# A change to a kernel

A Trainium2 kernel in Tile for eight cores. Each change is traced through the code before it is run; then its result is given, and at the end why.

## The inputs

From the reference program:

~~~python
D_MODEL = 1024
BATCH = 1
SEQ = 256
DEPTH = 2
GRID_W = 64
CTX_LEN = 256
N_MOD = 9
D_FF = 2816
GLA_HEADS = 4
GLA_DK = 64
GLA_DV = 128
GLA_GATE_RANK = 16
GLA_TAU = 16.0
GLA_CHUNK = 64
FOURIER_GROUPS = 4
FOURIER_CH = 128
MLA_HEADS = 8
MLA_NOPE = 64
MLA_ROPE = 32
MLA_V = 64
MLA_Q_RANK = 384
MLA_KV_RANK = 256
ROPE_BASE = 10000.0
Q_BLOCK = 128
N_BRANCH = 3
BRANCH_W = 512
EPS = 1e-6
IN_SPLIT = (
    ('gla_q', GLA_HEADS * GLA_DK),
    ('gla_k', GLA_HEADS * GLA_DK),
    ('gla_v', GLA_HEADS * GLA_DV),
    ('gla_g', GLA_HEADS * GLA_DV),
    ('gla_a_f', GLA_GATE_RANK),
    ('gla_a_b', GLA_GATE_RANK),
    ('fourier', FOURIER_GROUPS * FOURIER_CH),
    ('mla_cq', MLA_Q_RANK),
    ('mla_ckv', MLA_KV_RANK),
    ('mla_kr', MLA_ROPE),
    ('gates', N_BRANCH * D_MODEL),
)
D_IN = sum(s for _, s in IN_SPLIT)
kernel_name = 'hybrid_gla_fnet_mla_macaron'
_drawn_inputs = setup_float32
def setup_float32(seed: int = 0) -> dict:
    key = jax.random.key(0)
    ks = jax.random.split(key, 21)
    L, D = DEPTH, D_MODEL
    def nrm(k, shape, scale=1.0):
        return scale * jax.random.normal(k, shape, jnp.float32)
    return {
        'x': nrm(ks[0], (BATCH, SEQ, D)),
        'c': nrm(ks[1], (BATCH, D)),
        'ctx': nrm(ks[2], (BATCH, CTX_LEN, D)),
        'c_ctx': nrm(ks[3], (D,)),
        'w_mod': nrm(ks[4], (L, D, N_MOD * D), 0.5 * D ** -0.5),
        'b_mod': nrm(ks[5], (L, N_MOD * D), 0.01),
        'norm_pre': 1.0 + nrm(ks[6], (L, 3, D), 0.02),
        'norm_post': 1.0 + nrm(ks[7], (L, 3, D), 0.02),
        'ffn_w_gate': nrm(ks[8], (L, 2, D, D_FF), D ** -0.5),
        'ffn_w_up': nrm(ks[9], (L, 2, D, D_FF), D ** -0.5),
        'ffn_w_down': nrm(ks[10], (L, 2, D_FF, D), D_FF ** -0.5),
        'w_in': nrm(ks[11], (L, D, D_IN), D ** -0.5),
        'gla_w_decay': nrm(ks[12], (L, 2, GLA_GATE_RANK, GLA_HEADS * GLA_DK), GLA_GATE_RANK ** -0.5),
        'gla_b_decay': nrm(ks[13], (L, 2, GLA_HEADS * GLA_DK), 0.01),
        'gla_norm': 1.0 + nrm(ks[14], (L, GLA_DV), 0.02),
        'mla_q_norm': 1.0 + nrm(ks[15], (L, MLA_Q_RANK), 0.02),
        'mla_w_uq': nrm(ks[16], (L, MLA_Q_RANK, MLA_HEADS * (MLA_NOPE + MLA_ROPE)), MLA_Q_RANK ** -0.5),
        'mla_kv_norm': 1.0 + nrm(ks[17], (L, MLA_KV_RANK), 0.02),
        'mla_w_ukv': nrm(ks[18], (L, MLA_KV_RANK, MLA_HEADS * (MLA_NOPE + MLA_V)), MLA_KV_RANK ** -0.5),
        'w_branch': nrm(ks[19], (L, N_BRANCH, BRANCH_W, D), BRANCH_W ** -0.5),
        'w_out': nrm(ks[20], (L, D, D), D ** -0.5),
    }
def setup_float32(seed=0):
    import zlib
    import numpy as np
    out = dict(_drawn_inputs(seed))
    spreads = {}
    factors = {'b_mod': 2.719,
     'norm_pre': 3.586,
     'norm_post': 5.411,
     'gla_b_decay': 8.0,
     'gla_norm': 8.0,
     'mla_q_norm': 8.0,
     'mla_kv_norm': 8.0}
    for name, (base, spread) in spreads.items():
        noise = np.random.default_rng([zlib.crc32(name.encode()), seed]).standard_normal(out[name].shape)
        drawn = base * np.exp(spread * noise) if base else spread * noise
        out[name] = jnp.asarray(drawn.astype(out[name].dtype))
    for name, factor in factors.items():
        out[name] = (out[name] * factor).astype(out[name].dtype)
    return out
def setup_inputs():
    return {k: jnp.asarray(v).astype(jnp.bfloat16) for k, v in setup_float32(0).items()}
~~~

## The kernel

This version passes the check below. Parts that the changes do not touch are left out, as marked.

~~~python
import math
import numpy as np
import ml_dtypes
import concourse.bass as bass
from concourse import mybir
bf = mybir.dt.bfloat16
f32 = mybir.dt.float32
hf = mybir.dt.float16
AF = mybir.ActivationFunctionType
OP = mybir.AluOpType
AX = mybir.AxisListType
G8 = [list(range(8))]
EPS = 1e-6
CTX, LAT = 0, 1
# ... lines 15 to 30 left out
def _tables():
# ... lines 32 to 46 left out
    same = (s // 64) == (t // 64)
    so, to = s % 64, t % 64
# ... lines 49 to 84 left out
    const = np.concatenate(parts, 1).astype(np.float16)
# ... lines 86 to 90 left out
def kernel(tc, ins, outs):
    nc = tc.nc
    cols, const_np, own_np, cc_np = _tables()
    const_d = nc.inline_tensor(const_np, name="k_const")
    own_d = nc.inline_tensor(own_np, name="k_own")
    cc_d = nc.inline_tensor(cc_np, name="k_cc")
    out_ap = outs[0]
    if len(out_ap.shape) == 3:
        out_ap = out_ap[0]
    pid = nc.sync.partition_id()
    hd = pid // 2
    hp = pid % 2
    hq = (pid + 1) % 2
    oth = hd * 128 + hq * 64
    import contextlib
    with contextlib.ExitStack() as es:
        cp = es.enter_context(tc.sbuf_pool(name="cp", bufs=1))
        wp = es.enter_context(tc.sbuf_pool(name="wp", bufs=1))
        ap = es.enter_context(tc.sbuf_pool(name="ap", bufs=2))
        pp = es.enter_context(tc.psum_pool(name="pp", bufs=8))
        def ps(dt=f32):
            return pp.tile([128, 512] if dt == f32 else [128, 1024], dt, name="ps", tag="ps")
        K = cp.tile([128, const_np.shape[1]], hf, name="K")
# ... lines 114 to 120 stand in the diff
            nc.gpsimd.memset(epst[:, i:i + 1], d * EPS)
            epsb[d] = epst[:, i:i + 1]
        def sigmoid(t, clamp, src):
            nc.vector.tensor_scalar(clamp, src, -40.0, None, OP.max)
# ... lines 125 to 127 left out
        after = [None]
        def ld(out, in_):
            i = nc.sync.dma_start(out=out, in_=in_)
            if after[0] is not None:
                tc.add_manual_dep(i.ins, after[0].ins.name, mybir.DependencyInfo(mybir.DependencyClass.Sync, mybir.DependencyReason.DATA), reason="load pacing")
# ... lines 133 to 139 stand in the diff
            u = wp.tile([128, 8, 352], bf, name="wu", tag="wu", bufs=2)
# ... lines 141 to 164 stand in the diff
            nc.gpsimd.memset(wdec[:], 0.0)
# ... lines 166 to 228 stand in the diff
        identb = cp.tile([128, 128], bf, name="identb")
        nc.vector.tensor_copy(identb[:], ident)
        sgc = cp.tile([128, 4], f32, name="sgc")
        sigmoid(sgc[:, 0:2], sgc[:, 2:4], cvec[:])
        silc = cp.tile([128, 2], hf, name="silc")
        nc.vector.tensor_tensor(silc[:], sgc[:, 0:2], cvec[:], OP.mult)
# ... lines 235 to 248 left out
        def vectors(l):
            p2 = ps(bf)
            nc.tensor.transpose(p2[:, 0:120], vec1[l][:], identb[0:120, 0:120])
            nc.vector.tensor_scalar(v1[l][:, 0:48], p2[:, 0:48], 32.0, None, OP.mult)
            nc.vector.tensor_copy(v1[l][:, 48:120], p2[:, 48:120])
        def modulation(l, j, w):
            p = ps()
            for i in range(24):
                nc.tensor.matmul(p[:, 2 * i:2 * i + 2], lhsT=w[:, i * 128:(i + 1) * 128], rhs=silc[:], start=True, stop=True)
            ms = ap.tile([128, 48], f32, name="ms", tag="ms", bufs=2)
            cpy = nc.vector.tensor_copy(ms[:], p[:, 0:48])
            ma = ap.tile([128, 8, 48], f32, name="ma", tag="ma", bufs=1)
            allgather(ma[:], ms[:], "R p f -> S p R f")
            mb = cp.tile([128, 3, 8, 2], f32, name=f"mb{l}{j}")
            mf = mb[:].rearrange("p a b c -> p (a b c)")
            nc.vector.tensor_reduce(mf, ma[:].rearrange("p r f -> p f r"), axis=AX.X, op=OP.add)
            bb = v1[l][:, 48 + 24 * j:72 + 24 * j].unsqueeze(2).to_broadcast([128, 24, 2])
            nc.vector.tensor_tensor(mb[:].rearrange("p a b c -> p (a b) c"), mb[:].rearrange("p a b c -> p (a b) c"), bb, OP.add)
            A = cp.tile([128, 8, 2], f32, name=f"A{l}{j}")
            Gt = cp.tile([128, 8, 2], f32, name=f"G{l}{j}")
            pre = v1[l][:, 8 * j:8 * j + 8].unsqueeze(2).to_broadcast([128, 8, 2])
            post = v1[l][:, 24 + 8 * j:32 + 8 * j].unsqueeze(2).to_broadcast([128, 8, 2])
            nc.vector.scalar_tensor_tensor(A[:], mb[:, 1], 1.0, pre, OP.add, OP.mult)
            nc.vector.scalar_tensor_tensor(Gt[:], mb[:, 2], 1.0 if j == 1 else 0.5, post, OP.mult, OP.mult)
            def bc(a):
                return a.unsqueeze(2).to_broadcast([128, 8, 32])
            return lambda s: (bc(A[:, :, s]), bc(mb[:, 0, :, s]), bc(Gt[:, :, s])), cpy
# ... lines 276 to 285 left out
        X = []
        for s in range(2):
            X.append(cp.tile([128, 8, 32], f32, name=f"X{s}"))
        p = ps(bf)
        for k in range(8):
            nc.tensor.transpose(p[:, k * 64:k * 64 + 64], xin[:, k * 128:(k + 1) * 128], identb[0:64, 0:64])
# ... lines 292 to 294 left out
        def pre_norm(s, coef):
            A, B, _ = coef(s)
            sq = ap.tile([128, 8, 32], bf, name="sq", tag="sq", bufs=2)
            nc.scalar.activation(sq[:], X[s][:], AF.Square)
            u = ap.tile([128, 8, 32], f32, name="u", tag="u", bufs=2)
            nc.vector.tensor_tensor(u[:], X[s][:], A, OP.mult)
            yield 0, 0.5, False
            r = rsq([sq[:, k] for k in range(8)], 1024, 32)
            nc.vector.tensor_tensor(u[:], u[:], bk(r, 8), OP.mult)
            h = ap.tile([128, 8, 32], hf, name="h", tag="h", bufs=3)
# ... lines 305 to 311 stand in the diff
            _, _, Gc = coef(s)
            p = ps()
            for r in range(8):
                nc.tensor.matmul(p[:, 0:256], lhsT=scale_m, rhs=rv[:, r].rearrange("p k t -> p (k t)"), start=(r == 0), stop=(r == 7))
            pv = p[:, 0:256].rearrange("p (k t) -> p k t", k=8)
            sq = ap.tile([128, 8, 32], bf, name="sq", tag="sq", bufs=2)
            nc.scalar.activation(sq[:], pv, AF.Square)
            u = ap.tile([128, 8, 32], f32, name="u", tag="u", bufs=2)
            nc.vector.tensor_tensor(u[:], pv, Gc, OP.mult)
            yield 0.9, 0.5, False
            r = rsq([sq[:, k] for k in range(8)], 1024, 32)
            nc.vector.tensor_tensor(u[:], u[:], bk(r, 8), OP.mult)
            nc.vector.tensor_tensor(X[s][:], X[s][:], u[:], OP.add)
        def scatter_y(s, lhs_list):
            ys = ap.tile([128, 8, 8, 32], hf, name="ys", tag="ys", bufs=2)
            for d2 in range(4):
                p = ps()
# ... lines 329 to 335 stand in the diff
                    if e == 0:
                        nc.vector.tensor_copy(ov[:, e], pv[:, e])
                    else:
                        nc.scalar.copy(ov[:, e], pv[:, e])
                yield 0.22 * len(mm), 0, True
# ... lines 341 to 365 stand in the diff
                nc.vector.scalar_tensor_tensor(t[0:m], t[0:m], 1.0 / 16, g, OP.mult, OP.mult)
                sg.append(t)
# ... lines 368 to 381 stand in the diff
                m = 128 if t < 5 else 96
                for k in range(8):
                    nc.tensor.matmul(p[0:m, t * 32:t * 32 + 32], lhsT=wc[:, k, t * 128:t * 128 + m], rhs=h[:, k, :], start=(k == 0), stop=(k == 7))
            pv = p[:, 0:192].rearrange("p (t n) -> p t n", t=6)
            t5 = ap.tile([97, 32], hf, name="t5", tag="t5", bufs=2)
            nc.gpsimd.memset(t5[96:97, :], 1.0)
            nc.vector.tensor_tensor(t5[0:96, :], pv[0:96, 5, :], town[:, s], OP.mult)
            sq = ap.tile([128, 5, 32], bf, name="sqc", tag="sqc", bufs=2)
            nc.scalar.activation(sq[:], pv[:, 0:5], AF.Square)
# ... lines 391 to 397 stand in the diff
                nv = nrmv[l][:, lo:hi].unsqueeze(2).to_broadcast([128, hi - lo, 32])
# ... lines 399 to 424 stand in the diff
            for t in range(2):
# ... lines 426 to 432 stand in the diff
            for tt in range(2):
                for t in range(2):
                    nc.tensor.matmul(p[:, tt * 64:tt * 64 + 64], lhsT=cK[:, t, tt * 128:(tt + 1) * 128], rhs=wukv[:, t, 64:128], start=(t == 0), stop=(t == 1))
            nc.scalar.copy(vS[:], p[:, 0:128].rearrange("p (a b) -> p a b", a=2))
            return kT, vS
        def mla(l, s, cA, wuq, kvs, dst):
# ... lines 439 to 445 stand in the diff
            scale = 96 ** -0.5
            pT = ap.tile([128, 4, 256], hf, name="pT", tag="pT", bufs=1)
            Ps = []
            for qt in range(2):
                p = ps()
                for i, (kT, _) in enumerate(kvs):
                    nc.tensor.matmul(p[:, i * 256:(i + 1) * 256], lhsT=qT[:, qt * 128:(qt + 1) * 128], rhs=kT[:], start=True, stop=True)
                mx = ap.tile([128, 4], f32, name="mx", tag="mx", bufs=4)
                nc.vector.reduce_max(mx[:, 0:1], p[:, 0:nk], axis=AX.X)
                nc.vector.tensor_scalar(mx[:, 1:2], mx[:, 0:1], -scale, None, OP.mult)
                P = ap.tile([128, 512], hf, name="P", tag="P", bufs=2)
                nc.scalar.activation(P[:, 0:nk], p[:, 0:nk], AF.Exp, bias=mx[:, 1:2], scale=scale, accum_out=mx[:, 2:3])
                nc.vector.reciprocal(mx[:, 3:4], mx[:, 2:3])
                nc.vector.tensor_scalar(P[:, 0:nk], P[:, 0:nk], mx[:, 3:4], None, OP.mult)
                Ps.append(P)
# ... lines 461 to 471 left out
        def fourier(hA, wz):
            p = ztile(hA, wz, 448)
            xT = ap.tile([128, 256], hf, name="xT", tag="xT", bufs=1)
            nc.scalar.copy(xT[:], p[:, 0:256])
            yield 0.88, 0.6, False
            p = ps()
            for tt in range(2):
                nc.tensor.matmul(p[:, tt * 128:(tt + 1) * 128], lhsT=xT[:, tt * 128:(tt + 1) * 128], rhs=ccK[:], start=True, stop=True)
            a = ap.tile([128, 2, 128], hf, name="fa", tag="fa", bufs=1)
            nc.scalar.copy(a[:], p[:, 0:256].rearrange("p (a b) -> p a b", a=2))
            yield 0.12, 0.6, False
            p = ps()
            i = 0
            for tt in range(2):
                for c, nm in ((0, "Cn"), (64, "Sn")):
                    nc.tensor.matmul(p[0:64, 0:256], lhsT=a[:, tt, c:c + 64], rhs=kt(f"{nm}{tt}"), start=(i == 0), stop=(i == 3))
# ... lines 488 to 509 stand in the diff
            nc.scalar.copy(vT[:], pvt[:, 0:256])
            yield 0.88, 0, True
            tg = None
            if want_out:
                pg = ztile(hA, wz, 384, 64)
                tg = ap.tile([64, 256], hf, name="tg", tag="tg", bufs=2)
                tq = ap.tile([64, 256], f32, name="tq", tag="tq", bufs=1)
                sigmoid(tg[:], tq[:], pg[0:64, 0:256])
                nc.vector.tensor_tensor(tg[:], tg[:], pg[0:64, 0:256], OP.mult)
                yield 0.88, 0, True
            pv = ps(hf)
            for tt in range(2):
                nc.tensor.transpose(pv[:, tt * 128:(tt + 1) * 128], vT[:, tt * 128:(tt + 1) * 128], ident)
            v = ap.tile([128, 2, 128], hf, name="v", tag="v", bufs=2)
            nc.vector.tensor_copy(v[:], pv[:, 0:256].rearrange("p (a b) -> p a b", a=2))
# ... lines 525 to 531 stand in the diff
                lg = nc.tensor.matmul(p[:, tt * 128:(tt + 1) * 128], lhsT=aT[:, tt * 128:(tt + 1) * 128], rhs=wdec[:], start=True, stop=True)
            e = ap.tile([128, 256], f32, name="ge", tag="ge", bufs=1)
            nc.scalar.activation(e[:], p[:, 0:256], AF.Abs)
            nc.scalar.activation(e[:], e[:], AF.Exp, scale=-1.0)
            nc.scalar.activation(e[:], e[:], AF.Ln, bias=1.0)
            la = ap.tile([128, 2, 128], bf, name="la", tag="la", bufs=2)
            nc.vector.scalar_tensor_tensor(la[:].rearrange("p a b -> p (a b)"), p[:, 0:256], 0.0, e[:], OP.min, OP.subtract)
            return la, lg
        def gla_state(s, la, kS, qS, v, st, want_out):
            pE = ps()
            for tt in range(2):
                nc.tensor.matmul(pE[0:64, tt * 128:(tt + 1) * 128], lhsT=la[:, tt, 0:64], rhs=kt("triF"), start=True, stop=True)
                nc.tensor.matmul(pE[64:128, tt * 128:(tt + 1) * 128], lhsT=la[:, tt, 64:128], rhs=kt("triB"), start=True, stop=True)
            for tt in range(2):
                nc.tensor.matmul(pE[0:64, 256:261], lhsT=la[:, tt, 0:64], rhs=kt(f"pairF{tt}"), start=(tt == 0), stop=(tt == 1))
# ... lines 547 to 622 left out
            to = ap.tile([64, 256], f32, name="to", tag="to", bufs=1)
# ... lines 624 to 627 left out
        def gates(hA, wz):
            r = []
            for b in range(3):
                pg = ztile(hA, wz, 576 + b * 128)
                c = ap.tile([128, 256], f32, name="th", tag="th", bufs=2)
                tg = ap.tile([128, 256], hf, name="tgt", tag="tgt", bufs=3)
                sigmoid(tg[:], c[:], pg[:, 0:256])
                r.append(tg)
                yield 0.88, 0, True
            return r
        def merge(s, gts, acA, bA, wbac, wbb, wo):
            m = None
            for b in (1, 0, 2):
                tg = gts[b]
                pb = ps()
                for r in range(8):
                    if b == 0:
                        a, x = wbac[0:64, r, :], acA[0:64, r, :]
                    elif b == 1:
                        a, x = wbb[:, r, :], bA[:, r, :]
                    else:
                        a, x = wbac[64:128, r, :], acA[64:128, r, :]
                    nc.tensor.matmul(pb[:, 0:256], lhsT=a, rhs=x, start=(r == 0), stop=(r == 7))
                t = ap.tile([128, 256], hf, name="mt", tag="mt", bufs=2)
                nc.vector.tensor_tensor(t[:], tg[:], pb[:, 0:256], OP.mult)
                yield 0.88, (0.9 if b == 2 else 0), False
                if m is not None:
                    o = ap.tile([128, 256], hf, name=f"mo{b}", tag=f"mo{b}", bufs=1)
                    nc.vector.tensor_tensor(o[:], m[:], t[:], OP.add)
                    m = o
                else:
# ... lines 659 to 725 stand in the diff
                st = None
                if s == LAT:
                    yield from need(("st", l))
                    st = shared["st", l]
                st, qq, at, sb = yield from gla_state(s, la, kS, qS, v, st, out)
                if s == CTX:
                    shared["st", l] = st
                if not out:
                    return
# ... lines 735 to 769 stand in the diff
            i = min(now, key=lambda i: (bulk[i], i)) if now else min(cand, key=lambda i: ready[i])
            try:
                r = next(gens[i])
            except StopIteration:
                live[i] = False
                blocked = [False, False]
                continue
            if r is None:
                blocked[i] = True
                continue
# ... lines 780 to 785 stand in the diff
        for k in range(8):
            nc.tensor.transpose(po[0:32, k * 128:(k + 1) * 128], xo[:, k, :], identb[:])
        xt = cp.tile([32, 1024], bf, name="xt")
        nc.vector.tensor_copy(xt[:], po[0:32, :])
        xall = wp.tile([32, 8, 1024], bf, name="xall", tag="wz", bufs=1)
# ... lines 791 to 794 left out
~~~

## The check

Each version is built for the chip and then run in the instruction-level simulator with its race detector on. The run must end, and the outputs must be finite and agree with the reference within bounds. A version can fail by a data race, a semaphore race, a deadlock, NaN or inf, wrong values, a read of memory that it has not written, or a refusal by the build. The simulator fills memory that was never written with NaN and refuses most reads of bytes that still belong to an earlier tile. Tile gives a tile its slot at its first write; tiles of one tag take their slots in the order in which the code first writes them, while other ready work may be reordered; a deadlock over slots is found when the kernel is built. The race detector takes semaphore waits and drains, with what follows from them, as order. Queue order serves between TensorE's matmuls and transposes, except in the row-tile case below; on another engine it does not order a compute instruction's write after an earlier compute instruction's read, whatever the distance. It also counts as data races, when nothing orders them, two engines on one PSUM bank and 32-partition quadrant, reads included; two matmuls from different row tiles of one tiling mode into one bank and quadrant; and two Pool instructions in which different Q7 cores both read or both write the same 16 partitions, the cores being counted from each operand's start partition. A wait on an engine's compute instruction covers its earlier compute instructions. Most reads of SBUF or PSUM bytes last written under another tensor's name are refused, padding included.

## Change 1, to the kernel above

~~~diff
--- before.py
+++ after.py
@@ -114,7 +114,6 @@
         def kt(name, r=128):
             a, w = cols[name]
             return K[0:r, a:a + w]
-        nc.scalar.preload_act_table_set("natural_log_exp_and_others")
         epst = cp.tile([128, 4], f32, name="epst")
         epsb = {}
         for i, d in enumerate((1024, 384, 256, 128)):
@@ -133,7 +132,9 @@
             return i
         def load_mod(l, j):
             t = wp.tile([128, 3072], bf, name="wm", tag="wm", bufs=3)
-            ld(t[:], ins["w_mod"][l, :, j * 3072:(j + 1) * 3072])
+            for q2 in range(2):
+                ld(t[:, q2 * 1536:(q2 + 1) * 1536], ins["w_mod"][l, :, j * 3072 + q2 * 1536:j * 3072 + (q2 + 1) * 1536])
+                yield 1.15
             return t
         def load_gu(l, j):
             g = wp.tile([128, 8, 352], bf, name="wg", tag="wg", bufs=2)
@@ -141,24 +142,31 @@
             for nm, t in (("ffn_w_gate", g), ("ffn_w_up", u)):
                 for q2 in range(2):
                     ld(t[:, 4 * q2:4 * q2 + 4], ins[nm][l, j, 512 * q2:512 * q2 + 512].rearrange("(k p) f -> p k f", p=128))
+                    yield 1.08
             return g, u
         def load_d(l, j):
             d = wp.tile([128, 3, 1024], bf, name="wd", tag="wd", bufs=2)
-            ld(d[:, 0:2], ins["ffn_w_down"][l, j, 0:256].rearrange("(k p) f -> p k f", p=128))
-            ld(d[0:96, 2], ins["ffn_w_down"][l, j, 256:352])
+            for i in range(3):
+                m = min(128, 352 - 128 * i)
+                ld(d[0:m, i], ins["ffn_w_down"][l, j, 128 * i:128 * i + m])
+                yield 0.72
             return d
         def load_c(l):
             W = ins["w_in"][l].rearrange("(k p) f -> p k f", p=128)
             wc = wp.tile([128, 8, 736], bf, name="wc", tag="wc", bufs=1)
-            for q2 in range(2):
-                sl = slice(4 * q2, 4 * q2 + 4)
+            for q2 in range(4):
+                sl = slice(2 * q2, 2 * q2 + 2)
                 ld(wc[:, sl, 0:672], W[:, sl, 2080:2752])
+                yield 0.96
             ld(wc[:, :, 704:736], W[:, :, 1536:1568])
-            rot_o = wc[:, :, 672:704].rearrange("p k (a b c) -> p k a b c", a=2, b=2)
-            rot_i = wc[:, :, 640:672].rearrange("p k (a b c) -> p k a b c", a=2, b=2)
-            for b in range(2):
-                for a in range(2):
-                    nc.gpsimd.tensor_copy(rot_o[:, :, a, b], rot_i[:, :, a, 1 - b])
+            yield 0.36
+            def rot():
+                rot_o = wc[:, :, 672:704].rearrange("p k (a b c) -> p k a b c", a=2, b=2)
+                rot_i = wc[:, :, 640:672].rearrange("p k (a b c) -> p k a b c", a=2, b=2)
+                for b in range(2):
+                    for a in range(2):
+                        nc.gpsimd.tensor_copy(rot_o[:, :, a, b], rot_i[:, :, a, 1 - b])
+            later.append(rot)
             return wc
         def load_small(l):
             wdec = wp.tile([33, 128], bf, name="wdec", tag="wdec", bufs=2)
@@ -166,63 +174,143 @@
             for dr in range(2):
                 ld(wdec[16 * dr:16 * dr + 16, 64 * dr:64 * dr + 64], ins["gla_w_decay"][l, dr, :, bass.ds(hd * 64, 64)])
                 ld(wdec[32:33, 64 * dr:64 * dr + 64], ins["gla_b_decay"][l, dr:dr + 1, bass.ds(hd * 64, 64)])
+            yield 1.0
             wuq = wp.tile([128, 3, 128], bf, name="wuq", tag="wuq", bufs=2)
             ld(wuq[:, :, 0:96], ins["mla_w_uq"][l].rearrange("(k p) f -> p k f", p=128))
-            ro = wuq[:, :, 96:128].rearrange("p k (a b c) -> p k a b c", a=2, b=2)
-            ri = wuq[:, :, 64:96].rearrange("p k (a b c) -> p k a b c", a=2, b=2)
-            for b in range(2):
-                for a in range(2):
-                    nc.gpsimd.tensor_copy(ro[:, :, a, b], ri[:, :, a, 1 - b])
+            def rot():
+                ro = wuq[:, :, 96:128].rearrange("p k (a b c) -> p k a b c", a=2, b=2)
+                ri = wuq[:, :, 64:96].rearrange("p k (a b c) -> p k a b c", a=2, b=2)
+                for b in range(2):
+                    for a in range(2):
+                        nc.gpsimd.tensor_copy(ro[:, :, a, b], ri[:, :, a, 1 - b])
+            later.append(rot)
             wukv = wp.tile([128, 2, 128], bf, name="wukv", tag="wukv", bufs=2)
             ld(wukv[:], ins["mla_w_ukv"][l].rearrange("(k p) f -> p k f", p=128))
+            yield 0.8
             return wdec, wuq, wukv
         def load_z(l):
             W = ins["w_in"][l].rearrange("(k p) f -> p k f", p=128)
             wz = wp.tile([128, 8, 960], bf, name="wz", tag="wz", bufs=1)
+            def dup(a, b):
+                later.append(lambda: nc.gpsimd.tensor_copy(wz[:, :, a:a + 64], wz[:, :, b:b + 64]))
             ld(wz[:, :, 128:192], W[:, :, bass.ds(hd * 64 + 256, 64)])
+            dup(192, 128)
+            yield 0.73
             ld(wz[:, :, 256:320], W[:, :, bass.ds(pid * 64 + 512, 64)])
+            yield 0.73
             ld(wz[:, :, 320:384], W[:, :, bass.ds(oth + 512, 64)])
+            yield 0.73
             ld(wz[:, :, 0:64], W[:, :, bass.ds(hd * 64, 64)])
-            nc.gpsimd.tensor_copy(wz[:, :, 192:256], wz[:, :, 128:192])
-            nc.gpsimd.tensor_copy(wz[:, :, 64:128], wz[:, :, 0:64])
-            ld(wz[:, :, 448:576], W[:, :, bass.ds(hd * 128 + 1568, 128)])
+            dup(64, 0)
+            yield 0.73
             ld(wz[:, :, 384:448], W[:, :, bass.ds(pid * 64 + 1024, 64)])
+            yield 0.73
+            L["z", l] = wz
+            ld(wz[:, 0:4, 448:576], W[:, 0:4, bass.ds(hd * 128 + 1568, 128)])
+            yield 0.73
+            ld(wz[:, 4:8, 448:576], W[:, 4:8, bass.ds(hd * 128 + 1568, 128)])
+            yield 0.73
             for b in range(3):
-                ld(wz[:, :, 576 + b * 128:704 + b * 128], W[:, :, bass.ds(pid * 128 + 2752 + b * 1024, 128)])
+                for q2 in range(2):
+                    ld(wz[:, 4 * q2:4 * q2 + 4, 576 + b * 128:704 + b * 128], W[:, 4 * q2:4 * q2 + 4, bass.ds(pid * 128 + 2752 + b * 1024, 128)])
+                    yield 0.73
             return wz
         def load_out(l):
             wbac = wp.tile([128, 8, 128], bf, name="wbac", tag="wbac", bufs=1)
             wbb = wp.tile([64, 8, 128], bf, name="wbb", tag="wbb", bufs=1)
             ld(wbb[:], ins["w_branch"][l, 1].rearrange("(r p) f -> p r f", p=64))
+            yield 0.73
             ld(wbac[0:64], ins["w_branch"][l, 0].rearrange("(r p) f -> p r f", p=64))
+            yield 0.73
             ld(wbac[64:128], ins["w_branch"][l, 2].rearrange("(r p) f -> p r f", p=64))
+            yield 0.73
             wo = wp.tile([128, 1024], bf, name="wo", tag="wo", bufs=1)
             ld(wo[:], ins["w_out"][l])
+            yield 0.73
             return wbac, wbb, wo
+        def load_const(l):
+            w = const_np.shape[1]
+            for lo in range(nident, w, 640):
+                hi = min(w, lo + 640)
+                ld(K[:, lo:hi], const_d[:, lo:hi])
+                yield (hi - lo) * 0.00072
+            ld(ccK[:], cc_d[:, bass.ds(hp * 128, 128)])
+            ld(town[:, LAT], own_d[:, bass.ds(pid * 32, 32)])
+            later.append(lambda: nc.gpsimd.tensor_copy(town[:, CTX], kt("own0", 96)))
+            yield 0.3
+            return True
+        L = {}
+        uses = {}
+        later = []
+        queue = []
+        def used(key):
+            uses[key] = uses.get(key, 0) + 1
+        def enqueue(key, gen, dep=None):
+            queue.append([key, gen, dep])
+        def step(item):
+            try:
+                return next(item[1])
+            except StopIteration as e:
+                L[item[0]] = e.value
+                queue.remove(item)
+                return 0.0
+        def finish_later(n=0):
+            while len(later) > n:
+                later.pop(0)()
+        def pace(inst, t):
+            after[0] = inst
+            finish_later()
+            while t > 0.2:
+                ok = [q for q in queue if q[2] is None or uses.get(q[2][0], 0) >= q[2][1]]
+                if not ok:
+                    return
+                t -= step(ok[0])
+        def want(key):
+            if key not in L:
+                (item,) = [q for q in queue if q[0] == key]
+                assert item[2] is None or uses.get(item[2][0], 0) >= item[2][1], key
+                while key not in L:
+                    step(item)
+            finish_later()
+            return L[key]
+        def load_now(g):
+            while True:
+                try:
+                    next(g)
+                except StopIteration as e:
+                    return e.value
         cvec = cp.tile([128, 2], bf, name="cvec")
-        nc.scalar.dma_start(out=cvec[:, 0:1], in_=ins["c_ctx"][:].unsqueeze(1))
+        ld(cvec[:, 0:1], ins["c_ctx"][:].unsqueeze(1))
         nc.scalar.dma_start(out=cvec[:, 1:2], in_=ins["c"][0].unsqueeze(1))
-        wm00 = load_mod(0, 0)
+        nc.scalar.preload_act_table_set("natural_log_exp_and_others")
+        L["m", 0, 0] = load_now(load_mod(0, 0))
         xin = cp.tile([64, 1024], bf, name="xin")
         ld(xin[0:32, :], ins["ctx"][0])
         ld(xin[32:64, :], ins["x"][0])
         nident = cols["triF"][0]
-        ld(K[:, 0:nident], const_d[:, 0:nident])
+        nc.scalar.dma_start(out=K[:, 0:nident], in_=const_d[:, 0:nident])
         vec1 = []
         for l in range(2):
-            v = cp.tile([120, 128], bf, name=f"vec1_{l}")
-            (nc.scalar.dma_start if l == 0 else ld)(out=v[0:24, :], in_=ins["norm_pre"][l].rearrange("j (a b) -> (j a) b", b=128))
-            (nc.scalar.dma_start if l == 0 else ld)(out=v[24:48, :], in_=ins["norm_post"][l].rearrange("j (a b) -> (j a) b", b=128))
-            (nc.scalar.dma_start if l == 0 else ld)(out=v[48:120, :], in_=ins["b_mod"][l].rearrange("(a b) -> a b", b=128))
-            vec1.append(v)
-        wgu = load_gu(0, 0)
+            vec1.append(cp.tile([120, 128], bf, name=f"vec1_{l}"))
+        def load_vec1(l, eng):
+            v = vec1[l]
+            eng(out=v[0:24, :], in_=ins["norm_pre"][l].rearrange("j (a b) -> (j a) b", b=128))
+            eng(out=v[24:48, :], in_=ins["norm_post"][l].rearrange("j (a b) -> (j a) b", b=128))
+            eng(out=v[48:120, :], in_=ins["b_mod"][l].rearrange("(a b) -> a b", b=128))
+        load_vec1(0, nc.scalar.dma_start)
+        L["gu", 0, 0] = load_now(load_gu(0, 0))
         vec2 = cp.tile([12, 128], bf, name="vec2")
-        for l in range(2):
-            o = 6 * l
-            ld(vec2[o:o + 3, :], ins["mla_q_norm"][l].rearrange("(a b) -> a b", b=128))
-            ld(vec2[o + 3:o + 5, :], ins["mla_kv_norm"][l].rearrange("(a b) -> a b", b=128))
-            ld(vec2[o + 5:o + 6, 0:64], ins["gla_norm"][l:l + 1, bass.ds(hp * 64, 64)])
-            ld(vec2[o + 5:o + 6, 64:128], ins["gla_norm"][l:l + 1, bass.ds(hq * 64, 64)])
+        def load_vecs(l):
+            load_vec1(1, ld)
+            yield 0.5
+            for l in range(2):
+                o = 6 * l
+                ld(vec2[o:o + 3, :], ins["mla_q_norm"][l].rearrange("(a b) -> a b", b=128))
+                ld(vec2[o + 3:o + 5, :], ins["mla_kv_norm"][l].rearrange("(a b) -> a b", b=128))
+                ld(vec2[o + 5:o + 6, 0:64], ins["gla_norm"][l:l + 1, bass.ds(hp * 64, 64)])
+                ld(vec2[o + 5:o + 6, 64:128], ins["gla_norm"][l:l + 1, bass.ds(hq * 64, 64)])
+                yield 0.8
+            return True
         town = cp.tile([96, 2, 32], hf, name="town")
         ccK = cp.tile([128, 128], hf, name="ccK")
         ident, half, eight, ones = kt("ident"), kt("half"), kt("eight"), kt("ones")
@@ -305,7 +393,7 @@
             nc.vector.tensor_tensor(h[:], u[:], B, OP.add)
             return h
         def gather_h(s, h):
-            hA = ap.tile([128, 8, 8, 32], hf, name=f"hA{s}", tag=f"hA{s}", bufs=2)
+            hA = ap.tile([128, 8, 8, 32], hf, name=f"hA{s}", tag=f"hA{s}", bufs=1)
             allgather(hA[:], h[:], "R p k t -> S p R k t")
             return hA
         def residual(s, coef, rv, scale_m):
@@ -329,7 +417,9 @@
                 for e in range(2):
                     mm = lhs_list(2 * d2 + e)
                     for i, (a, b) in enumerate(mm):
-                        nc.tensor.matmul(p[:, e * 256:(e + 1) * 256], lhsT=a, rhs=b, start=(i == 0), stop=(i == len(mm) - 1))
+                        q = nc.tensor.matmul(p[:, e * 256:(e + 1) * 256], lhsT=a, rhs=b, start=(i == 0), stop=(i == len(mm) - 1))
+                        if e == 0 and i == 0 and d2 < 2 and len(mm) > 1:
+                            pace(q, 0.65)
                 pv = p[:].rearrange("p (k s t) -> p k s t", k=2, s=8)
                 ov = ys[:, :, 2 * d2:2 * d2 + 2, :].rearrange("p s k t -> p k s t")
                 for e in range(2):
@@ -341,25 +431,21 @@
             rv = ap.tile([128, 8, 8, 32], hf, name=f"rv{s}", tag=f"rv{s}", bufs=1)
             alltoall(rv[:], ys[:], "R p S k t -> S p R k t")
             return rv
-        def ffn(s, hA, w, wdl, gate=None):
-            wg, wu = w
+        def ffn(l, j, s, hA):
+            wg, wu = want(("gu", l, j))
             acts = []
-            first = [None]
-            def proj(ww, ft, m, o):
+            def proj(ww, ft, m):
+                o = ps()[0:m, 0:256]
                 for k in range(8):
                     i = nc.tensor.matmul(o, lhsT=ww[:, k, ft * 128:ft * 128 + m], rhs=hA[:, :, k, :], start=(k == 0), stop=(k == 7))
-                    if first[0] is None:
-                        first[0] = i
+                    if k == 0:
+                        pace(i, 0.85)
+                return o
             ms = (128, 128, 96)
-            pg = [ps(), ps()]
-            pu = [ps(), ps()]
             sg = []
             for ft in range(3):
                 m = ms[ft]
-                g = pg[ft // 2][0:m, (ft % 2) * 256:(ft % 2) * 256 + 256]
-                proj(wg, ft, m, g)
-                if ft == 0 and gate is not None:
-                    gate(first[0])
+                g = proj(wg, ft, m)
                 c = ap.tile([128, 256], f32, name="th", tag="th", bufs=2)
                 t = ap.tile([128, 256], hf, name="sg", tag="sg", bufs=3)
                 sigmoid(t[0:m], c[0:m], g)
@@ -368,14 +454,16 @@
                 yield 0.88, 0, True
             for ft in range(3):
                 m = ms[ft]
-                u = pu[ft // 2][0:m, (ft % 2) * 256:(ft % 2) * 256 + 256]
-                proj(wu, ft, m, u)
+                u = proj(wu, ft, m)
                 a = ap.tile([128, 256], hf, name="act", tag="act", bufs=6)
                 nc.vector.tensor_tensor(a[0:m], sg[ft][0:m], u, OP.mult)
                 acts.append((a, m))
                 yield 0.88, (0.5 if ft == 2 else 0), True
-            wd = wdl()
-            return (yield from scatter_y(s, lambda dt: [(wd[0:m, i, dt * 128:(dt + 1) * 128], a[0:m]) for i, (a, m) in enumerate(acts)]))
+            used(("gu", l, j))
+            wd = want(("d", l, j))
+            rv = yield from scatter_y(s, lambda dt: [(wd[0:m, i, dt * 128:(dt + 1) * 128], a[0:m]) for i, (a, m) in enumerate(acts)])
+            used(("d", l, j))
+            return rv
         def gather_c(l, s, h, wc):
             p = ps()
             for t in range(6):
@@ -391,7 +479,8 @@
             yield 1.4, 0.5, False
             p2 = ps()
             nc.tensor.matmul(p2[:, 0:32], lhsT=kt("M", 97), rhs=t5[:], start=True, stop=True)
-            pay = ap.tile([128, 6, 32], hf, name="pay", tag="pay", bufs=2)
+            pay = ap.tile([128, 8, 32], hf, name="pay", tag="pay", bufs=2)
+            nc.gpsimd.memset(pay[:, 6:8, :], 0.0)
             nc.vector.tensor_copy(pay[:, 5, :], p2[:, 0:32])
             for lo, hi, d in ((0, 3, 384), (3, 5, 256)):
                 r = rsq([sq[:, t] for t in range(lo, hi)], d, 32)
@@ -399,26 +488,27 @@
                 u = ap.tile([128, 5, 32], f32, name="uc", tag="uc", bufs=2)
                 nc.vector.tensor_tensor(u[:, lo:hi], pv[:, lo:hi], nv, OP.mult)
                 nc.vector.tensor_tensor(pay[:, lo:hi], u[:, lo:hi], bk(r, hi - lo), OP.mult)
-            cA = ap.tile([128, 8, 6, 32], hf, name=f"cA{s}", tag=f"cA{s}", bufs=1)
+            cA = ap.tile([128, 8, 8, 32], hf, name=f"cA{s}", tag=f"cA{s}", bufs=1)
             allgather(cA[:], pay[:], "R p k t -> S p R k t")
             return cA
-        def ztile(hA, wz, c, m=128):
+        def ztile(hA, wz, c, m=128, z_pace=0.85):
             p = ps()
             for k in range(8):
-                nc.tensor.matmul(p[0:m, 0:256], lhsT=wz[:, k, c:c + m], rhs=hA[:, :, k, :], start=(k == 0), stop=(k == 7))
+                i = nc.tensor.matmul(p[0:m, 0:256], lhsT=wz[:, k, c:c + m], rhs=hA[:, :, k, :], start=(k == 0), stop=(k == 7))
+                if k == 0 and z_pace:
+                    pace(i, z_pace)
             return p
-        p = ps(bf)
-        nc.tensor.transpose(p[:, 0:12], vec2[:], identb[0:12, 0:12])
-        v2 = cp.tile([128, 12], f32, name="v2")
-        nc.vector.tensor_copy(v2[:], p[:, 0:12])
-        nrmv = []
-        for l in range(2):
-            o = 6 * l
-            t = cp.tile([128, 6], f32, name=f"nrmv{l}")
-            nc.vector.tensor_scalar(t[:, 0:3], v2[:, o:o + 3], math.sqrt(384.0), None, OP.mult)
-            nc.vector.tensor_scalar(t[:, 3:5], v2[:, o + 3:o + 5], 16.0, None, OP.mult)
-            nc.vector.tensor_scalar(t[:, 5:6], v2[:, o + 5:o + 6], math.sqrt(128.0), None, OP.mult)
-            nrmv.append(t)
+        nrmv = [cp.tile([128, 6], f32, name=f"nrmv{l}") for l in range(2)]
+        def vectors2():
+            p = ps(bf)
+            nc.tensor.transpose(p[:, 0:12], vec2[:], identb[0:12, 0:12])
+            for l in range(2):
+                o = 6 * l
+                t = nrmv[l]
+                nc.vector.tensor_scalar(t[:, 0:3], p[:, o:o + 3], math.sqrt(384.0), None, OP.mult)
+                nc.vector.tensor_scalar(t[:, 3:5], p[:, o + 3:o + 5], 16.0, None, OP.mult)
+                nc.vector.tensor_scalar(t[:, 5:6], p[:, o + 5:o + 6], math.sqrt(128.0), None, OP.mult)
+            vectors(1)
         def rope_keys(l, s, cA, wukv):
             kT = ap.tile([128, 256], hf, name=f"kT{s}", tag=f"kT{s}", bufs=1)
             p = ps()
@@ -426,7 +516,7 @@
                 nc.tensor.matmul(p[0:64, 0:256], lhsT=wukv[:, t, 0:64], rhs=cA[:, :, 3 + t, :], start=(t == 0), stop=(t == 1))
             nc.scalar.copy(kT[0:64, :], p[0:64, 0:256])
             nc.gpsimd.tensor_copy(kT[64:128, :].rearrange("p (r t) -> p r t", r=8), cA[64:128, :, 5, :])
-            cK = ap.tile([128, 2, 256], hf, name="cK", tag="cK", bufs=2)
+            cK = ap.tile([128, 2, 256], hf, name="cK", tag="cK", bufs=1)
             nc.vector.tensor_copy(cK[:].rearrange("p k (r t) -> p k r t", r=8), cA[:, :, 3:5, :].rearrange("p r k t -> p k r t"))
             vS = ap.tile([128, 2, 64], hf, name=f"vS{s}", tag=f"vS{s}", bufs=1)
             p = ps()
@@ -439,7 +529,7 @@
             p = ps()
             for t in range(3):
                 nc.tensor.matmul(p[:, 0:256], lhsT=wuq[:, t, :], rhs=cA[:, :, t, :], start=(t == 0), stop=(t == 2))
-            qT = ap.tile([128, 256], hf, name="qT", tag="qT", bufs=2)
+            qT = ap.tile([128, 256], hf, name="qT", tag="qT", bufs=1)
             nc.vector.tensor_tensor(qT[:], p[:, 0:256], kt(f"T{s}"), OP.mult)
             yield 0.33, 0.5, False
             nk = len(kvs) * 256
@@ -488,22 +578,16 @@
                     i += 1
             yb = ap.tile([64, 256], hf, name="yb", tag="yb", bufs=2)
             nc.scalar.copy(yb[:], p[0:64, 0:256])
-            bA = ap.tile([64, 8, 256], hf, name="bA", tag="bA", bufs=1)
+            bA = ap.tile([64, 8, 256], hf, name="bA", tag="bA", bufs=2)
             allgather(bA[:], yb[:], "R p f -> S p R f")
             return bA
         def gla_z(s, hA, wz, want_out):
-            kq = ps()
-            for o, c in ((0, 128), (256, 0)):
-                if o and not want_out:
-                    continue
-                for k in range(8):
-                    nc.tensor.matmul(kq[:, o:o + 256], lhsT=wz[:, k, c:c + 128], rhs=hA[:, :, k, :], start=(k == 0), stop=(k == 7))
-                if o == 0:
-                    kS = ap.tile([128, 256], hf, name="kS", tag="kS", bufs=2)
-                    nc.scalar.copy(kS[:], kq[:, 0:256])
-                else:
-                    qS = ap.tile([128, 256], hf, name="qS", tag="qS", bufs=2)
-                    nc.vector.tensor_copy(qS[:], kq[:, 256:512])
+            kS = ap.tile([128, 256], hf, name="kS", tag="kS", bufs=2)
+            nc.scalar.copy(kS[:], ztile(hA, wz, 128)[:, 0:256])
+            yield 0.88, 0, True
+            if want_out:
+                qS = ap.tile([128, 256], hf, name="qS", tag="qS", bufs=2)
+                nc.vector.tensor_copy(qS[:], ztile(hA, wz, 0)[:, 0:256])
                 yield 0.88, 0, True
             pvt = ztile(hA, wz, 256)
             vT = ap.tile([128, 256], hf, name="vT", tag="vT", bufs=1)
@@ -525,7 +609,7 @@
             yield 0.12, 0, True
             return kS, (qS if want_out else None), v, tg
         def gla_la(s, cA, wdec):
-            aT = ap.tile([33, 256], hf, name="aT", tag="aT", bufs=2)
+            aT = ap.tile([33, 256], hf, name="aT", tag="aT", bufs=1)
             nc.gpsimd.tensor_copy(aT[:].rearrange("p (r t) -> p r t", r=8), cA[0:33, :, 5, :])
             p = ps()
             for tt in range(2):
@@ -659,67 +743,62 @@
                     m = t
             return (yield from scatter_y(s, lambda dt: [(wo[:, dt * 128:(dt + 1) * 128], m[:])]))
         coefs = {}
-        L = {"gu00": wgu}
         shared = {}
-        def gate_at(*names):
-            def g(inst):
-                after[0] = inst
-                for n, fn in names:
-                    L[n] = fn()
-            return g
         def start():
             vectors(0)
-            coefs[0, 0], cpy = modulation(0, 0, wm00)
+            coefs[0, 0], cpy = modulation(0, 0, L["m", 0, 0])
             after[0] = cpy
-            L["d00"] = load_d(0, 0)
-            ld(K[:, nident:], const_d[:, nident:])
-            ld(ccK[:], cc_d[:, bass.ds(hp * 128, 128)])
-            ld(town[:, LAT], own_d[:, bass.ds(pid * 32, 32)])
-            nc.vector.tensor_copy(town[:, CTX], kt("own0", 96))
-        gates_at = {
-            ("fa", 0, 0): gate_at(("m01", lambda: load_mod(0, 1)), ("c", lambda: load_c(0))),
-            ("fa", 0, 1): gate_at(("small", lambda: load_small(0)), ("z", lambda: load_z(0))),
-            ("la", 0, 0): gate_at(("out", lambda: load_out(0)), ("m02", lambda: load_mod(0, 2)), ("gu01", lambda: load_gu(0, 1))),
-            ("la", 0, 1): gate_at(("d01", lambda: load_d(0, 1)), ("m10", lambda: load_mod(1, 0)), ("gu10", lambda: load_gu(1, 0)), ("d10", lambda: load_d(1, 0))),
-            ("fb", 0, 0): gate_at(("c", lambda: load_c(1)), ("small", lambda: load_small(1))),
-            ("fb", 0, 1): gate_at(("m11", lambda: load_mod(1, 1)), ("z", lambda: load_z(1))),
-            ("fa", 1, 0): gate_at(("out", lambda: load_out(1))),
-            ("la", 1, 0): gate_at(("m12", lambda: load_mod(1, 2)), ("gu11", lambda: load_gu(1, 1)), ("d11", lambda: load_d(1, 1))),
-        }
+        for key, fn, dep in (
+            (("d", 0, 0), load_d, None), (("const", 0), load_const, None), (("c", 0), load_c, None), (("vecs", 0), load_vecs, None),
+            (("m", 0, 1), load_mod, None), (("small", 0), load_small, None), (("z", 0), load_z, None), (("out", 0), load_out, None),
+            (("m", 0, 2), load_mod, None), (("gu", 0, 1), load_gu, None), (("d", 0, 1), load_d, None),
+            (("m", 1, 0), load_mod, None), (("gu", 1, 0), load_gu, (("gu", 0, 0), 2)), (("d", 1, 0), load_d, (("d", 0, 0), 2)),
+            (("m", 1, 1), load_mod, (("m", 0, 1), 1)), (("c", 1), load_c, (("c", 0), 2)), (("small", 1), load_small, None),
+            (("z", 1), load_z, (("z", 0), 2)), (("out", 1), load_out, (("out", 0), 2)), (("m", 1, 2), load_mod, (("m", 0, 2), 1)),
+            (("gu", 1, 1), load_gu, (("gu", 0, 1), 2)), (("d", 1, 1), load_d, (("d", 0, 1), 2)),
+        ):
+            enqueue(key, fn(*key[1:]), dep)
         def need(key):
             while key not in shared:
                 yield None
         def coef_of(l, j, s):
             if (l, j) not in coefs:
-                if (l, j) == (1, 0):
-                    vectors(1)
-                coefs[l, j], _ = modulation(l, j, L[f"m{l}{j}"])
+                coefs[l, j], _ = modulation(l, j, want(("m", l, j)))
+                used(("m", l, j))
             return coefs[l, j]
         def stream(s):
             h = yield from pre_norm(s, coefs[0, 0])
             hA = gather_h(s, h)
-            yield 0.2, 4.0, True
+            yield 0.2, 0.7, True, 1.46
             for l in range(2):
                 last = l == 1
-                rv = yield from ffn(s, hA, L[f"gu{l}0"], lambda: L[f"d{l}0"], gates_at.get(("fa", l, s)))
+                rv = yield from ffn(l, 0, s, hA)
+                yield 0, 1.2, False, 1.46
                 c1 = coef_of(l, 1, s)
-                yield 0.5, 3.2, False
                 yield from residual(s, coefs[l, 0], rv, eight)
                 yield 0.22, 1.7, False
                 h = yield from pre_norm(s, c1)
                 hN = gather_h(s, h)
                 yield 0.22, 1.5, False
-                cA = yield from gather_c(l, s, h, L["c"])
-                yield 0.2, 0.5, True
+                want(("const", 0))
+                if "nrmv" not in shared:
+                    want(("vecs", 0))
+                    vectors2()
+                    shared["nrmv"] = 1
+                cA = yield from gather_c(l, s, h, want(("c", l)))
+                used(("c", l))
+                yield 0.2, 0.3, True
                 out = (s == LAT) or not last
-                wdec, wuq, wukv = L["small"]
-                kS, qS, v, tg = yield from gla_z(s, hN, L["z"], out)
+                wdec, wuq, wukv = want(("small", l))
+                if ("z", l) not in L:
+                    want(("z", l))
+                wz = L["z", l]
+                kS, qS, v, tg = yield from gla_z(s, hN, wz, out)
                 la, lg = gla_la(s, cA, wdec)
-                if ("la", l, s) in gates_at:
-                    gates_at["la", l, s](lg)
                 yield 0.12, 1.9, False
                 if out:
-                    bA = yield from fourier(hN, L["z"])
+                    wz = want(("z", l))
+                    bA = yield from fourier(hN, wz)
                 kvs = rope_keys(l, s, cA, wukv)
                 shared["kv", l, s] = kvs
                 yield 0.7, 0.5, False
@@ -735,35 +814,38 @@
                 ac = ap.tile([128, 256], hf, name="ac", tag="ac", bufs=2)
                 yield from mla(l, s, cA, wuq, [kvs] if s == CTX else [kvs, shared["kv", l, CTX]], ac)
                 yield from gla_out(l, s, v, qq, at, sb, tg, ac)
-                acA = ap.tile([128, 8, 256], hf, name="acA", tag="acA", bufs=1)
+                acA = ap.tile([128, 8, 256], hf, name="acA", tag="acA", bufs=2)
                 allgather(acA[:], ac[:], "R p f -> S p R f")
                 yield 0.1, 0, True
-                gts = yield from gates(hN, L["z"])
+                gts = yield from gates(hN, wz)
+                used(("z", l))
                 c2 = coef_of(l, 2, s)
-                yield 0.4, 2.0, False
-                rv = yield from merge(s, gts, acA, bA, *L["out"])
-                yield 0.2, 3.2, False
+                wout = want(("out", l))
+                yield 0.4, 0.8, False
+                rv = yield from merge(s, gts, acA, bA, *wout)
+                used(("out", l))
+                yield 0.2, 1.2, False, 1.46
                 yield from residual(s, coefs[l, 1], rv, ident)
                 yield 0.22, 1.7, False
                 h = yield from pre_norm(s, c2)
                 hA = gather_h(s, h)
-                yield 0.22, 4.0, True
-                rv = yield from ffn(s, hA, L[f"gu{l}1"], lambda: L[f"d{l}1"], gates_at.get(("fb", l, s)))
+                yield 0.22, 2.5, True, 1.46
+                rv = yield from ffn(l, 1, s, hA)
+                yield 0, 1.2, False, 1.46
                 if not last:
                     c0 = coef_of(1, 0, s)
-                yield 0.5, 3.2, False
                 yield from residual(s, coefs[l, 2], rv, eight)
                 if not last:
                     yield 0.22, 1.7, False
                     h = yield from pre_norm(s, c0)
                     hA = gather_h(s, h)
-                    yield 0.22, 4.0, True
+                    yield 0.22, 2.5, True, 1.46
         es.enter_context(tc.manual_schedule())
         start()
         gens = [stream(CTX), stream(LAT)]
         ready, bulk, live = [0.0, 0.0], [False, False], [True, True]
         blocked = [False, False]
-        clock = 0.0
+        clock = xfree = 0.0
         while any(live):
             cand = [i for i in range(2) if live[i] and not blocked[i]]
             now = [i for i in cand if ready[i] <= clock]
@@ -780,6 +862,9 @@
             blocked = [False, False]
             clock = max(clock, ready[i]) + r[0]
             ready[i], bulk[i] = clock + r[1], r[2]
+            if len(r) > 3:
+                xfree = max(xfree, ready[i]) + r[3]
+                ready[i] = xfree + 0.4
         xo = cp.tile([128, 8, 32], bf, name="xo")
         nc.vector.tensor_copy(xo[:], X[LAT][:])
         po = ps(bf)
~~~

### Trace

1. Hunks in order.
   - Activation-table preload moves behind the two `cvec` loads.
   - `load_mod`, `load_gu`, `load_d`, `load_c`, `load_small`, `load_z` and `load_out` become generators. Pool copies move into `later`.
   - New: `load_const`, `load_vecs`, `queue`, `pace`, `want`, `step`, `load_now`.
   - `hA` bufs 2→1, `cK`/`qT`/`aT` 2→1, `bA`/`acA` 1→2. `pay` grows 6→8 slices, and `cA` with it.
   - `ffn` takes one PSUM tile per projection. `gla_z` uses `ztile`. `vectors2` replaces `v2`.
   - `gates_at` is replaced by the queue with use counts. Yields change, and `xfree` is added to the ordering loop.

2. Start-up. `L["m",0,0] = load_now(load_mod(0,0))` runs both halves, 0:1536 and 1536:3072, and returns `t`. `K[:, 0:nident]` comes from the scalar queue, and its first reader is the `identb` copy. Columns from `nident` on arrive with `load_const`. Can anything read them early? `ident`, `half`, `eight` and `ones` are the names taken outside the stream. `want(("const", 0))` stands before `gather_c`, whose `kt("M", 97)` is a printed later-column reader. `residual` before it uses only `eight` and `ones`. Closed by that `want`.

3. `town`. `ld(town[:, LAT], ...)` is in `load_const`, and the CTX half is a Pool copy placed in `later`. `want` ends with `finish_later()` even when the key is already in `L`, so the copy is emitted before `gather_c` reads `town[:, s]`. Both operands are SBUF fp16 [96, 32], legal for Pool.

4. `vec1`, `vec2`, `nrmv`. `load_vecs` writes all 12 rows of `vec2` (rows o..o+5 for o=0 and 6; the last row in two 64-column halves). `want(("vecs", 0))` precedes `vectors2`. The three `tensor_scalar` ops read one PSUM operand and write SBUF. `nrmv[l]` is filled before `gather_c`. `vectors(1)` runs there too, and its first reader, `modulation(1, 0)`, is emitted at the end of layer 0.

5. Deferred rotations. `wuq[:, :, 96:128]` and `wc[:, :, 672:704]` are written by `rot`. `want(("small", l))` and `want(("c", l))` both flush `later` before handing the tile out. `load_d` writes 128, 128 and 96 rows, and readers use `wd[0:m, i]` with the same m.

6. Early publication of `wz`. `L["z", l] = wz` is executed at the sixth `next`, before columns 448:960 are complete. After that `want(("z", l))` returns at once. Can `fourier` or `gates` read columns not yet loaded?
   - Loads by call: 1 = 128:192, 2 = 256:320, 3 = 320:384, 4 = 0:64, 5 = 384:448, 6 and 7 = the halves of 448:576, 8 and 9 = gate 0, 10 and 11 = gate 1, 12 and 13 = gate 2.
   - If the key is absent at `if ("z", l) not in L`, `want` runs all 13 calls. The open case is a key just set, with call 6 the last done.
   - Are the copies `dup(192,128)` and `dup(64,0)` emitted? They were appended at calls 1 and 4, and `want(("small", l))` just above flushes them.

7. Pacing for that case. At `gla_z` every item ahead of z in the queue has been wanted: for layer 0 d, const, c, vecs, m01, small; for layer 1 also z0, out0, m02, gu01, d01, m10, gu10, d10, m11, c1, small1. So z is first among the allowed items. `pace(i, 0.85)` with a 0.73 step leaves 0.12, which is one call per `ztile`.
   - `gla_z` with output has four `ztile` calls (128, 0, 256, 384): calls 7, 8, 9, 10.
   - `fourier` reads 448:576, which needs 6 and 7: done. Its own pace makes call 11.
   - Gate 0 needs 8 and 9: done; its pace makes 12. Gate 1 needs 10 and 11: done; its pace makes 13. Gate 2 needs 12 and 13: done, with nothing to spare.
   - The other stream's paces only add calls. CTX in layer 1 makes two paces, but returns before gates and skips `fourier`. The count closes.

8. Weight slots. `wm` has three slots: m10 reuses m00's, read in `start`; m11 and m12 wait on one use of m01 and m02. `gu`, `d`, `c`, `z` and `out` wait for two uses, and `used` follows emission of the readers. So each reusing DMA follows its readers in program order, and so does the matmul in `after[0]`. No backward wait arises on the sync queue.

9. The assertion in `want`. `("z", 1)` needs two uses of `("z", 0)`, so CTX must not reach layer-1 `gla_z` before LAT emits its layer-0 gates. Between them CTX has its own gates, merge, two feed-forwards and several waits of 1.2 to 2.5 plus `xfree`, and LAT is runnable in those gaps once `st` is set. The ordering loop makes this remote. Layer-1 `out`, `gu11`, `d11` and `m12` are wanted by LAT only.

10. Activation slots cut to one. `hA{s}`: the feed-forward's last reader is emitted before `hN`, and `gates` before the next `hA`. `cK` and `aT` are written and read without a yield between. `qT` is written, then `yield 0.33, 0.5, False`, then read. Could the other stream write `qT` in that gap? CTX enters `mla` in the same resumption that sets `shared["st", l]`, while LAT must still pass `gla_state` before its own `mla`. CTX is ready again after 0.5 and wins ties by index. The remaining yields of `mla` and `gla_state` are left out, so this is likely rather than proven.

11. Other shared tags. `tgt` has three slots held from `gates` to `merge`. LAT starting gates in CTX's gap would wait on CTX's later reads. The gap was 2.0 and is now 0.8, so that window shrinks, though the schedule as a whole moves. `bA` and `acA` gained a slot each.

12. PSUM and PE. Each projection holds one bank, read soon after; `kq` no longer holds one bank across two groups. Between k=0 and k=1, `pace` emits only DMAs and Pool copies and memsets, so no other `start=True` clears the group's bits. The Trainium skill states that such a clear covers the whole bank and the written quadrants.

13. `pay[:, 6:8]` is zeroed by Pool, so the wider gather reads written bytes. Slices 0:3, 3:5 and 5 are written as before. The gather helper is left out; its pattern, `"R p k t -> S p R k t"`, is passed at the call and names axes, not sizes.

14. Space per partition: `hA` −8192, `bA` +4096, `acA` +4096, `cA` +2048, `cK` −1024, `qT` −512, `aT` −512, `pay` +256, `v2` −48: about +208 bytes. The total cannot be formed from the printed lines.

15. Weighing. No certain fault was found. The riskiest new access is the gates' read of a `wz` published half-loaded, closed by `pace(i, z_pace)` in `ztile` at one call per tile. What remains is a slot deadlock through a changed stream order (`qT`, `tgt`), possible but not shown. The forecast is a pass.

Verdict before the run: it passes the check (chance of passing: 66 in 100).

### Result

The version passed the check.

## Why change 1 passed

A near version deadlocked:

~~~text
concourse.bass_interp.DeadlockException: Deadlock detected!
Tile bA_1154 (needed by I-1155, InstRemoteDMABroadcastHostgenTriggerAnt from kernel.py::324) is waiting for a slot of tag 'bA' (without tag= or offset=, a tile's tag is its name) of pool 'ap' (bufs=1); all of that tag's slots are held by bA_999.
If the tiles on a line above must be live at the same time, raise bufs= for their tag or give some of them another tag.
Core 0, ins I-1156, InstRegisterAlu from kernel.py::324 deadlocked waiting for instruction I-1155, InstRemoteDMABroadcastHostgenTriggerAnt from kernel.py::324 to start in instruction I-1156
[cut]
~~~

From that version to this one:

~~~diff
--- before.py
+++ after.py
@@ -394,5 +394,5 @@
             return h
         def gather_h(s, h):
-            hA = ap.tile([128, 8, 8, 32], hf, name=f"hA{s}", tag=f"hA{s}", bufs=2)
+            hA = ap.tile([128, 8, 8, 32], hf, name=f"hA{s}", tag=f"hA{s}", bufs=1)
             allgather(hA[:], h[:], "R p k t -> S p R k t")
             return hA
@@ -579,5 +579,5 @@
             yb = ap.tile([64, 256], hf, name="yb", tag="yb", bufs=2)
             nc.scalar.copy(yb[:], p[0:64, 0:256])
-            bA = ap.tile([64, 8, 256], hf, name="bA", tag="bA", bufs=1)
+            bA = ap.tile([64, 8, 256], hf, name="bA", tag="bA", bufs=2)
             allgather(bA[:], yb[:], "R p f -> S p R f")
             return bA
@@ -815,5 +815,5 @@
                 yield from mla(l, s, cA, wuq, [kvs] if s == CTX else [kvs, shared["kv", l, CTX]], ac)
                 yield from gla_out(l, s, v, qq, at, sb, tg, ac)
-                acA = ap.tile([128, 8, 256], hf, name="acA", tag="acA", bufs=1)
+                acA = ap.tile([128, 8, 256], hf, name="acA", tag="acA", bufs=2)
                 allgather(acA[:], ac[:], "R p f -> S p R f")
                 yield 0.1, 0, True
~~~

The place most likely to break is the slot of `bA`. `fourier` gathers into `bA`, and `merge` reads it much later, `bA[:, r, :]`, after many yields. With the new waits the other stream can reach its own `fourier` before that read has been emitted. Tiles of one tag get slots in the order of their first writes, so with one slot the second gather waits for a reader that stands behind it.

The near version shows this. It keeps `name="bA", tag="bA", bufs=1`, and its message says bA_1154, needed by a remote broadcast, waits while "all of that tag's slots are held by bA_999". The message names no stream; CTX and LAT of one layer are the likely pair. The version here has `name="bA", tag="bA", bufs=2`, one slot per stream. Layer 1 CTX skips `fourier` (`if out:`), and each stream emits its own merge before its next `fourier`, so at most two are live.

`acA`, also written before `merge` reads it, gets a second slot in the same step. `hA{s}` drops to one, which is enough because its tag is per stream and each `hA` is read out before that stream's next gather. That cut likely frees the space: 4096 bytes from each of two tags against 4096 for each of `bA` and `acA`.

On a chip. No chip run of this version is shown, and a pass in the simulator leaves that open.

The trace in hindsight. The forecast was right, but no step decided it. The place most likely to deadlock, `bA` held from `fourier` to `merge` across both streams, got only step 11's "`bA` and `acA` gained a slot each"; no step asked whether two are live together.

Step 8 is right in "m10 reuses m00's": `wm` has three slots, taken by m00, m01 and m02, so m10 does reuse m00's; the count holds, and nothing there fails. Step 14's sum recounts to +208.

Steps 9 and 10 rested on the ordering loop and left-out yields; the pass settles that the assertion, `qT` and `tgt` do not stop this build. Step 6 is false in "`want` runs all 13 calls": its loop is `while key not in L:`, and the sixth call sets `L["z", l] = wz`, so `want` stops there with columns 448:960 incomplete. An absent key therefore ends in the same open case, which the count in step 7 closes.

To carry over. When a change alters the order in which two interleaved streams emit their work, count for each tag they share how many tiles are live between first write and last read, and compare that with `bufs`.
